# A change to a kernel

A Trainium2 kernel in Tile. Each change is traced through the code before it is run; then its result is given, and at the end why.

## The inputs

From the reference program:

~~~python
D_MODEL = 1024
BATCH = 1
SEQ = 256
DEPTH = 1
D_INNER = D_MODEL
M_WIDTH = D_INNER // 2
M_HEADS = 4
M_HEAD_DIM = M_WIDTH // M_HEADS
H_WIDTH = D_INNER - M_WIDTH
H_GROUPS = 8
HYENA_ORDER = 2
N_DIR = 2
CHUNK = 128
FILTER_EMB = 33
FILTER_HIDDEN = 64
N_SIN = 3
DECAY_TARGET = 1e-2
FAST_DECAY_PCT = 0.3
SLOW_DECAY_PCT = 1.5
D_FF = 4 * D_MODEL
N_GATE = 2 * N_DIR * M_HEADS
EPS = 1e-6
OFF_MQ = 0
OFF_MK = OFF_MQ + M_WIDTH
OFF_HV = OFF_MK + M_WIDTH
OFF_HX1 = OFF_HV + H_WIDTH
OFF_HX2 = OFF_HX1 + H_WIDTH
N_CONV = OFF_HX2 + H_WIDTH
OFF_MV = N_CONV
OFF_MO = OFF_MV + M_WIDTH
OFF_GATE = OFF_MO + M_WIDTH
N_IN = OFF_GATE + N_GATE
MIX_WIDTH = D_MODEL
ATTN_WIDTH = MIX_WIDTH // 2
POOL_WIDTH = MIX_WIDTH - ATTN_WIDTH
N_HEADS = 8
HEAD_DIM = ATTN_WIDTH // N_HEADS
DILATED_BRANCHES = ((128, 1), (512, 4), (2048, 16))
MAX_SPAN = 2048
Q_BLOCK = 128
POOL_WINDOWS = (2, 4, 8, 16)
POOL_GROUP = POOL_WIDTH // len(POOL_WINDOWS)
PEER_HEADS = 8
PEER_NKEYS = 128
N_MOD = 6
def setup_inputs(seed=0):
    out = dict(first_inputs(seed))
    for name, value in second_inputs(seed + 1).items():
        if name != "x":
            out[name + "_2"] = value
    return out
def setup_inputs(seed=0):
    import zlib
    import numpy as np
    out = dict(_drawn_inputs(seed))
    spreads = {}
    factors = {'b_ada_2': 7.25, 'norm1_g_2': 7.321, 'pool_scale_2': 5.168, 'norm2_g_2': 4.818}
    for name, (base, spread) in spreads.items():
        noise = np.random.default_rng([zlib.crc32(name.encode()), seed]).standard_normal(out[name].shape)
        drawn = base * np.exp(spread * noise) if base else spread * noise
        out[name] = __import__('jax').numpy.asarray(drawn.astype(out[name].dtype))
    for name, factor in factors.items():
        out[name] = (out[name] * factor).astype(out[name].dtype)
    return out
~~~

## The kernel

This version passes the check below. Parts that the changes do not touch are left out, as marked.

~~~python
import math
from contextlib import ExitStack
import numpy as np
import concourse.bass as bass
import concourse.tile as tile
from concourse import mybir
F32 = mybir.dt.float32
# ... lines 8 to 13 stand in the diff
S = 256
D = 1024
# ... lines 16 to 21 stand in the diff
        at = 0
        for name, n in (("mix_pre", 8), ("mlp_pre", 8), ("cw0", 20), ("cw1", 20), ("cw2", 20), ("cb", 20),
                        ("ynorm", 8), ("pool_scale", 4), ("c", 8), ("gate_b", 2), ("freq", 3), ("fb", 3),
                        ("norm1", 8)):
            _COLS[name] = (at, at + n)
            at += n
        _COLS["all"] = (0, at)
# ... lines 29 to 33 left out
NKEEP = 384
def kernel_body(tc, A, out):
    nc = tc.nc
    V, SC, G, PE = nc.vector, nc.scalar, nc.gpsimd, nc.tensor
    PS = bass.MemoryType.PSUM
    base, at = {}, 0
    for name, n in CHUNKS:
        base[name] = at
        at += n
    colmap = _cols_layout()
    cmap, at = {}, 0
    for name, n in CONST:
        cmap[name] = (at, at + n)
        at += n
# ... lines 48 to 59 stand in the diff
        nc.sync.dma_start(cols, A["cols"])
        cst = res.tile([128, NKEEP], F32, name="cst")
        nc.sync.dma_start(cst, A["cst"][:, :NKEEP])
        dft = []
        def col(name, i):
            a, _ = colmap[name]
            return cols[:, a + i:a + i + 1]
        def const(name):
            a, b = cmap[name]
            return cst[:, a:b] if b <= NKEEP else dft[0][:, a - NKEEP:b - NKEEP]
        ident = const("ident")
        ones = res.tile([128, 128], F32, name="ones")
# ... lines 72 to 95 left out
        def transposed(src, hi, lo, scale):
            for k in range(8):
                if k % 2 == 0:
                    p = bank()
                q = p[:, (k % 2) * 256:(k % 2) * 256 + 256]
                for t in range(2):
                    PE.transpose(q[:, t * 128:t * 128 + 128], src[t][:, k * 128:k * 128 + 128], ident)
                s, b = scale(k)
                if b is None:
                    if s is None:
                        SC.copy(hi[:, k, :], q)
                        V.tensor_sub(lo[:, k, :], q, hi[:, k, :].bitcast(F32))
                    else:
                        SC.activation(hi[:, k, :], q, AF.Copy, scale=s)
                        V.scalar_tensor_tensor(lo[:, k, :], q, s, hi[:, k, :].bitcast(F32), op0=OP.mult,
                                               op1=OP.subtract)
                else:
                    f = tiny.tile([128, 256], F32, name="tr_f")
                    V.tensor_scalar(f, q, s, b, op0=OP.mult, op1=OP.add)
                    SC.copy(hi[:, k, :], f)
                    V.tensor_sub(lo[:, k, :], f, hi[:, k, :].bitcast(F32))
        def bcast(name, parts=128, pool=res):
            a = A[name]
            n = a.shape[-1]
            t = pool.tile([parts, n], F32, name="bc_" + name)
# ... lines 121 to 148 stand in the diff
            dft.append(p1.tile([128, NCONST - NKEEP], F32, name="dft"))
            nc.sync.dma_start(dft[0], A["cst"][:, NKEEP:])
            wgate = raw.tile([128, 2048], F32, name="raw")
            nc.sync.dma_start(wgate, A["wg"])
            hn = [p1.tile([128, 8, 256], F32R, name="act_" + n) for n in ("hi", "lo")]
            xs = [p1.tile([128, D], F32, name=f"xs{t}") for t in range(2)]
# ... lines 155 to 159 left out
            with ExitStack() as fs:
                p0 = fs.enter_context(tc.tile_pool(name="p0", bufs=1))
# ... lines 162 to 169 left out
                for i in range(3):
# ... lines 171 to 174 left out
                    kk = p0.tile([64, 256], F32, name="kk")
# ... lines 176 to 186 left out
                for o in range(2):
# ... lines 188 to 193 left out
                        kb = p0.tile([128, 512], F32, name="kb")
# ... lines 195 to 203 left out
                    for k in range(2):
                        for nm_, m, src in (("c", "cosf", ev), ("s", "sinf", od)):
                            p = bank()
                            for t in range(2):
                                PE.matmul(p, const(m)[:, t * 256 + k * 128:t * 256 + k * 128 + 128], src[o][t],
                                          start=t == 0, stop=t == 1)
# ... lines 210 to 221 stand in the diff
            SC.activation(ab, ab, AF.Ln, bias=1.0)
            V.scalar_tensor_tensor(gf, gf, 0.0, ab, op0=OP.min, op1=OP.subtract)
            bc, cm = (p1.tile([128, 256], F32, name=n) for n in ("bcum", "cmax"))
            V.memset(bc, 0.0)
            V.memset(cm, 0.0)
            V.tensor_tensor_scan(bc[0:4], gf[0:4], gf[0:4], 0.0, op0=OP.add, op1=OP.bypass)
            V.tensor_tensor_scan(bc[32:36, ::-1], gf[32:36, ::-1], gf[32:36, ::-1], 0.0, op0=OP.add, op1=OP.bypass)
# ... lines 229 to 236 left out
            for st in range(2):
                PE.transpose(p[:, st * 128:st * 128 + 128], av[:, st * 128:st * 128 + 128], ident)
                PE.transpose(p[:, 256 + st * 128:384 + st * 128], nm[:, st * 128:st * 128 + 128], ident)
            aT = p1.tile([128, 2, 36], F32, name="aT")
            enm = p1.tile([128, 2, 36], F32, name="enm")
            pv = p.rearrange("p (a s r) -> p a s r", a=2, s=2)
            V.tensor_copy(aT, pv[:, 0, :, :36])
            SC.activation(enm, pv[:, 1, :, :36], AF.Exp)
# ... lines 245 to 255 stand in the diff
                                           op1=OP.add)
                    V.scalar_tensor_tensor(cv[i][:, :255], p[:, 1:], col("cw2", i), cv[i][:, :255], op0=OP.mult,
                                           op1=OP.add)
                    if i < 8:
                        SC.activation(cv[i], cv[i], AF.Silu)
                        continue
                    g, c = divmod(i - 8, 4)
                    q = bank()
                    for t in range(2):
                        if (g, t) not in tok:
                            tok[g, t] = pb.tile([128, 512], F32, name=f"tok{g}{t}")
                        PE.transpose(q[:, t * 128:t * 128 + 128], cv[i][:, t * 128:t * 128 + 128], ident)
                        SC.copy(tok[g, t][:, c * 128:c * 128 + 128], q[:, t * 128:t * 128 + 128])
# ... lines 269 to 281 stand in the diff
                conv_chunk(j)
            mv = [pb.tile([128, 512], F32, name=f"mv{t}") for t in range(2)]
            mo = [pb.tile([128, 512], F32, name=f"mo{t}") for t in range(2)]
            tok_major("mv", lambda t, p: SC.copy(mv[t], p))
            tok_major("mo", lambda t, p: SC.activation(mo[t], p, AF.Sigmoid))
            psw = {}
            for h in range(4):
                sp = bank()
# ... lines 290 to 292 left out
                for d in range(2):
                    r = h + 32 * d
                    e = bank()
                    sel = ident[:, r:r + 1].to_broadcast([128, 128])
# ... lines 297 to 311 left out
            for t in range(2):
# ... lines 313 to 326 left out
                for d in range(2):
# ... lines 328 to 334 left out
                    for h in range(4):
                        hs = slice(h * 128, h * 128 + 128)
# ... lines 337 to 343 left out
                for h in range(4):
                    hs = slice(h * 128, h * 128 + 128)
# ... lines 346 to 355 left out
            for o in range(2):
                zs = []
                for k in range(2):
# ... lines 359 to 364 left out
                    zc, zn, tmp = (s1.tile([128, 512], F32, name=n) for n in ("zc", "zn", "tmp"))
# ... lines 366 to 368 left out
                    tmp = s1.tile([128, 512], F32, name="tmp")
# ... lines 370 to 384 left out
            for t in range(2):
                sq = s1.tile([128, 512], F32, name="tmp")
                SC.activation(sq, z[t], AF.Square)
                ss = s1.tile([128, 8], F32, name="hss")
                V.tensor_reduce(ss, sq.rearrange("p (g c) -> p g c", g=8), axis=AX.X, op=OP.add)
                rs = s1.tile([128, 8], F32, name="hrs")
                rsqrt(rs, ss, 8, 1.0 / 64)
                V.tensor_mul(yy[t][:, 512:].rearrange("p (h c) -> p h c", h=8),
                             z[t].rearrange("p (h c) -> p h c", h=8), rs[:, :, None].to_broadcast([128, 8, 64]))
            yt = [p1.tile([128, 8, 256], F32R, name="act_" + n) for n in ("hi", "lo")]
            transposed(yy, yt[0], yt[1], lambda k: (col("ynorm", k), None))
# ... lines 396 to 409 stand in the diff
                    r = row_rstd(acc[t], scr[t])
                    for n in range(2):
                        s = slice(n * 512, n * 512 + 512)
                        V.scalar_tensor_tensor(scr[t][:, s], acc[t][n], r, gain[:, s], op0=OP.mult, op1=OP.mult)
# ... lines 414 to 420 stand in the diff
        SC.activation(silc, cols[:, colmap["c"][0]:colmap["c"][1]], AF.Silu)
        mod = pc_.tile([128, 6 * D], F32, name="mod")
        G.memset(mod, 0.0)
        nc.sync.dma_start(mod[0:1, :], A["b_ada"])
        def ada(i):
            k, third = divmod(i, 3)
            r = load("ada", i)
# ... lines 428 to 430 left out
        with ExitStack() as b2:
            p2 = b2.enter_context(tc.tile_pool(name="p2", bufs=1))
            s2 = b2.enter_context(tc.tile_pool(name="s2", bufs=2))
            xs = [p2.tile([128, D], F32, name=f"xs{t}") for t in range(2)]
            hn = [p2.tile([128, 8, 256], F32R, name="act_" + n) for n in ("hi", "lo")]
            for t in range(2):
                r = row_rstd(x[t], xs[t])
                V.tensor_scalar(xs[t], x[t], r, None, op0=OP.mult)
            transposed(xs, hn[0], hn[1], lambda k: (col("mlp_pre", k), None))
# ... lines 440 to 450 stand in the diff
                    hh = s2.tile([128, 256], F32R, name=f"hh{u}")
                    hl = s2.tile([128, 256], F32R, name=f"hl{u}")
# ... lines 453 to 465 stand in the diff
                    ai += 1
# ... lines 467 to 493 stand in the diff
            dbias = p3.tile([128, 8, 384], F32, name="dbias")
            nc.sync.dma_start(dbias, A["dbias"])
# ... lines 496 to 503 stand in the diff
                r = row_rstd(x[t], xs[t])
                V.tensor_scalar(xs[t], x[t], r, None, op0=OP.mult)
# ... lines 506 to 535 stand in the diff
                    for lev in range(g + 1):
                        sh = 1 << lev
                        nx = s3.tile([128, 256], F32, name="win")
                        SC.copy(nx[:, :sh], cur[:, :sh])
# ... lines 540 to 549 left out
            for t in range(2):
                n = 128 * (t + 1)
                ts = slice(t * 128, t * 128 + 128)
                for hp in range(4):
                    po = bank()
                    for u in range(2):
                        h = 2 * hp + u
                        us = slice(64 * u, 64 * u + 64)
                        sp = bank()
# ... lines 559 to 564 left out
                        SC.activation(sc[:, :n], sc[:, :n], AF.Exp, scale=0.125, bias=mx[:, 1:2],
                                      accum_out=mx[:, 2:3])
# ... lines 567 to 570 left out
                        pT = s3.tile([128, 256], F32, name="pT")
                        SC.copy(pT[:, :n], sp[:, 256:256 + n])
                        for st in range(t + 1):
                            PE.matmul(po[us, :128], va[st][:, h * 64:h * 64 + 64], pT[:, st * 128:st * 128 + 128],
                                      start=st == 0, stop=st == t)
                    SC.copy(mt[0][:, hp, ts], po[:, :128])
# ... lines 577 to 691 stand in the diff
def _constants():
    f = np.float32
    k = np.arange(256)
    ang = 2 * np.pi * (k[None, :] + 0.5) * k[:, None] / 512.0
    c, s = np.cos(ang), np.sin(ang)
    fwd = lambda m: m.reshape(2, 128, 256).transpose(1, 0, 2).reshape(128, 512)
    i = np.arange(128)
    le = i[:, None] <= i[None, :]
    parts = {
        "ident": np.eye(128), "cosf": fwd(c), "sinf": fwd(s), "cosi": fwd(c.T / 256.0), "sini": fwd(s.T / 256.0),
        "maskf": np.where(le, 0.0, NEG), "maskb": np.where(le.T, 0.0, NEG),
        "iota16": np.broadcast_to(np.tile(np.arange(16), 16), (128, 256)),
# ... lines 704 to 720 left out
    bias = np.where(ok, np.log(np.where(ok, cnt, 1.0)), 0.0)[None] - np.array(
        [2.0 ** (-(h + 1)) for h in range(8)])[:, None, None] * dl[None]
    bias = np.where(ok[None], bias * 8.0, NEG).astype(f)
    dbias = np.concatenate([bias[:, :128, :128], bias[:, 128:, :]], axis=2).transpose(1, 0, 2)
    return cst, window, zt, icnt, np.ascontiguousarray(dbias)
def kernel(**inputs):
    import concourse.bacc as _bacc
    from concourse.bass_utils import run_bass_kernel_spmd as _run
    I = {k: np.asarray(v) for k, v in inputs.items()}
# ... lines 730 to 770 left out
    w1p = np.zeros((64, 64), f)
    w1p[:33] = I["filt_w1"]
    hyf = np.concatenate([zt, w1p, I["filt_w2"], I["filt_w3"], I["filt_w4"]], axis=1)
    arrays = {
        "x": I["x"].reshape(2, 128, 1024), "cols": cols, "cst": cst, "ws": ws, "wg": wg, "hyf": hyf,
        "window": window, "filt_bias": I["filt_bias"].reshape(1, 1024), "b_ada": I["b_ada_2"],
# ... lines 777 to 783 stand in the diff
    args = {k: nc.dram_tensor("in_" + k, v.shape, mybir.dt.from_np(v.dtype), kind="ExternalInput").ap()
            for k, v in arrays.items()}
    out = nc.dram_tensor("out_0_dram", (1, 256, 1024), F32, kind="ExternalOutput").ap()
# ... lines 787 to 790 left out
~~~

## The check

Each version is built for the chip and then run in the instruction-level simulator with its race detector on. The run must end, and the outputs must be finite and agree with the reference within bounds. A version can fail by a data race, a semaphore race, a deadlock, NaN or inf, wrong values, a read of memory that it has not written, or a refusal by the build. The simulator fills memory that was never written with NaN and refuses most reads of bytes that still belong to an earlier tile. Tile gives a tile its slot at its first write; tiles of one tag take their slots in the order in which the code first writes them, while other ready work may be reordered; a deadlock over slots is found when the kernel is built.

## Change 1, to the kernel above

~~~diff
--- before.py
+++ after.py
@@ -8,6 +8,7 @@
 F32R = mybir.dt.float32r
 I32 = mybir.dt.int32
 U32 = mybir.dt.uint32
+BF = mybir.dt.bfloat16
 AF = mybir.ActivationFunctionType
 OP = mybir.AluOpType
 AX = mybir.AxisListType
@@ -16,6 +17,10 @@
 EPS = 1e-6
 MAGIC = 12582912.0
 NEG = -1e30
+ND = 192
+NG = 256 - ND
+NBLK = 128
+LEAD = 80
 _COLS = {}
 def _cols_layout():
     if not _COLS:
@@ -48,12 +53,15 @@
     NCONST = at
     with ExitStack() as top:
         res = top.enter_context(tc.tile_pool(name="res", bufs=1))
+        htp = top.enter_context(tc.tile_pool(name="htp", bufs=1))
         tiny = top.enter_context(tc.tile_pool(name="tiny", bufs=2))
+        xstack = ExitStack()
+        xp = xstack.enter_context(tc.tile_pool(name="xp", bufs=1))
         ptr = top.enter_context(tc.tile_pool(name="ptr", bufs=4, space=PS))
         pacc = top.enter_context(tc.tile_pool(name="pacc", bufs=1, space=PS))
         def bank():
             return ptr.tile([128, 512], F32, name="bank")
-        x = [res.tile([128, D], F32, name=f"x{t}") for t in range(2)]
+        x = [xp.tile([128, D], F32, name=f"x{t}") for t in range(2)]
         for t in range(2):
             nc.sync.dma_start(x[t], A["x"][t])
         cols = res.tile([128, colmap["all"][1]], F32, name="cols")
@@ -121,28 +129,40 @@
             nc.sync.dma_start(t, bass.AP(tensor=a.tensor, offset=a.offset, ap=[[0, parts], [1, n]]))
             return t
         streams = ExitStack()
-        raw = streams.enter_context(tc.tile_pool(name="raw", bufs=5, side="right"))
-        whl = streams.enter_context(tc.tile_pool(name="whl", bufs=2, side="right"))
+        raw = streams.enter_context(tc.tile_pool(name="raw", bufs=3, side="right"))
+        whl = streams.enter_context(tc.tile_pool(name="whl", bufs=3, side="right"))
         def load(name, i):
             r = raw.tile([128, 2048], F32, name="raw")
             nc.sync.dma_start(r, A["ws"][base[name] + i])
             return r
-        def split(r, n=2048):
-            h = whl.tile([128, 2048], F32R, name="whi")
-            l = whl.tile([128, 2048], F32R, name="wlo")
-            for j in range(0, n, 1024):
-                SC.copy(h[:, j:j + 1024], r[:, j:j + 1024])
-                V.tensor_sub(l[:, j:j + 1024], r[:, j:j + 1024], h[:, j:j + 1024].bitcast(F32))
+        def split(r, half, eng=V):
+            h = whl.tile([128, 1024], F32R, name="whi")
+            l = whl.tile([128, 1024], F32R, name="wlo")
+            src = r[:, half * 1024:half * 1024 + 1024]
+            SC.copy(h, src)
+            eng.tensor_sub(l, src, h.bitcast(F32))
             return h, l
+        def chunk(r):
+            hs = [split(r, 0), split(r, 1)]
+            def at(c, n):
+                h, l = hs[c // 1024]
+                c %= 1024
+                return h[:, c:c + n], l[:, c:c + n]
+            return at
         def mm3(o, lh, ll, rh, rl, start, stop):
             PE.matmul(o, ll, rh, start=start, stop=False)
             PE.matmul(o, lh, rl, start=False, stop=False)
             PE.matmul(o, lh, rh, start=False, stop=stop)
-        def chan_major(o, w, off, act):
-            h, l = w
+        def chan_pair(w, act, n=256):
+            ps = [bank(), bank()]
             for k in range(8):
-                s = slice(k * 256 + off, k * 256 + off + 128)
-                mm3(o, h[:, s], l[:, s], act[0][:, k, :], act[1][:, k, :], k == 0, k == 7)
+                for u in range(2):
+                    c = 0
+                    for hi, lo in act:
+                        m = hi.shape[-1]
+                        mm3(ps[u][:, c:c + m], *w(k * 256 + u * 128, 128), hi[:, k, :], lo[:, k, :], k == 0, k == 7)
+                        c += m
+            return [p[:, :256] for p in ps]
         with ExitStack() as b1:
             p1 = b1.enter_context(tc.tile_pool(name="p1", bufs=1))
             s1 = b1.enter_context(tc.tile_pool(name="s1", bufs=2))
@@ -210,12 +230,10 @@
                             spec[o, k, nm_] = p1.tile([128, 512], F32, name=f"sp{o}{k}{nm_}")
                             SC.copy(spec[o, k, nm_], p)
             pb = b1.enter_context(tc.tile_pool(name="pb", bufs=1))
-            wgs = split(wgate)
+            wgs = chunk(wgate)
             gi, gf = (p1.tile([128, 256], F32, name="g" + n) for n in "if")
-            for j, dst in enumerate((gi, gf)):
-                p = bank()
-                chan_major(p[:, :256], wgs, j * 128, hn)
-                SC.activation(dst, p[:, :256], AF.Identity, bias=col("gate_b", j))
+            for j, (dst, p) in enumerate(zip((gi, gf), chan_pair(wgs, [hn]))):
+                SC.activation(dst, p, AF.Identity, bias=col("gate_b", j))
             ab = s1.tile([128, 256], F32, name="ab")
             V.scalar_tensor_tensor(ab, gf, -1.0, gf, op0=OP.mult, op1=OP.max)
             SC.activation(ab, ab, AF.Exp, scale=-1.0)
@@ -245,11 +263,9 @@
             cv = {}
             tok = {}
             def conv_chunk(j):
-                w = split(load("conv", j))
-                for u in range(2):
+                w = chunk(load("conv", j))
+                for u, p in enumerate(chan_pair(w, [hn])):
                     i = 2 * j + u
-                    p = bank()[:, :256]
-                    chan_major(p, w, u * 128, hn)
                     cv[i] = pb.tile([128, 256], F32, name=f"cv{i}") if i < 8 else s1.tile([128, 256], F32, name="cvh")
                     SC.activation(cv[i], p, AF.Identity, scale=col("cw1", i), bias=col("cb", i))
                     V.scalar_tensor_tensor(cv[i][:, 1:], p[:, :255], col("cw0", i), cv[i][:, 1:], op0=OP.mult,
@@ -269,13 +285,13 @@
             def tok_major(name, evac):
                 ps = [pacc.tile([128, 512], F32, name=f"acc{t}") for t in range(2)]
                 for c in range(2):
-                    h, l = split(load(name, c))
+                    w = chunk(load(name, c))
                     for kk in range(4):
                         k = 4 * c + kk
                         for t in range(2):
                             s = slice(t * 128, t * 128 + 128)
-                            w = slice(kk * 512, kk * 512 + 512)
-                            mm3(ps[t], hn[0][:, k, s], hn[1][:, k, s], h[:, w], l[:, w], k == 0, k == 7)
+                            ww = w(kk * 512, 512)
+                            mm3(ps[t], hn[0][:, k, s], hn[1][:, k, s], *ww, k == 0, k == 7)
                 for t in range(2):
                     evac(t, ps[t])
             for j in range(4):
@@ -396,14 +412,14 @@
             def out_proj(name, act):
                 acc = [[pacc.tile([128, 512], F32, name=f"acc{2 * t + n}") for n in range(2)] for t in range(2)]
                 for c in range(4):
-                    h, l = split(load(name, c))
+                    w = chunk(load(name, c))
                     for kk in range(2):
                         k = 2 * c + kk
                         for t in range(2):
                             s = slice(t * 128, t * 128 + 128)
                             for n in range(2):
-                                w = slice(kk * 1024 + n * 512, kk * 1024 + n * 512 + 512)
-                                mm3(acc[t][n], act[0][:, k, s], act[1][:, k, s], h[:, w], l[:, w], k == 0, k == 7)
+                                ww = w(kk * 1024 + n * 512, 512)
+                                mm3(acc[t][n], act[0][:, k, s], act[1][:, k, s], *ww, k == 0, k == 7)
                 return acc
             def add_normed(acc, gain, scr):
                 for t in range(2):
@@ -414,7 +430,8 @@
                     V.tensor_add(x[t], x[t], scr[t])
             xs = [p1.tile([128, D], F32, name=f"xs{t}") for t in range(2)]
             add_normed(out_proj("wout", yt), bcast("norm_mix_post", pool=p1), xs)
-        late = top.enter_context(tc.tile_pool(name="late", bufs=1))
+        rstack = ExitStack()
+        rowp = rstack.enter_context(tc.tile_pool(name="rowp", bufs=1))
         cond = ExitStack()
         pc_ = cond.enter_context(tc.tile_pool(name="pc", bufs=1))
         silc = pc_.tile([128, 8], F32, name="silc")
@@ -440,11 +457,9 @@
             acc = [[pacc.tile([128, 512], F32, name=f"acc{2 * t + n}") for n in range(2)] for t in range(2)]
             ai = 0
             for c in range(16):
-                w1 = split(load("w1", c))
+                w1 = chunk(load("w1", c))
                 hs = []
-                for u in range(2):
-                    p = bank()[:, :256]
-                    chan_major(p, w1, u * 128, hn)
+                for u, p in enumerate(chan_pair(w1, [hn])):
                     rl = s2.tile([128, 256], F32, name="relu")
                     SC.activation(rl, p, AF.Relu)
                     V.scalar_tensor_tensor(rl, p, 0.0, rl, op0=OP.max, op1=OP.mult)
@@ -453,13 +468,13 @@
                     SC.copy(hh, rl)
                     V.tensor_sub(hl, rl, hh.bitcast(F32))
                     hs.append((hh, hl))
-                h, l = split(load("w2", c))
+                w = chunk(load("w2", c))
                 for kk in range(2):
                     for t in range(2):
                         s = slice(t * 128, t * 128 + 128)
                         for n in range(2):
-                            w = slice(kk * 1024 + n * 512, kk * 1024 + n * 512 + 512)
-                            mm3(acc[t][n], hs[kk][0][:, s], hs[kk][1][:, s], h[:, w], l[:, w],
+                            ww = w(kk * 1024 + n * 512, 512)
+                            mm3(acc[t][n], hs[kk][0][:, s], hs[kk][1][:, s], *ww,
                                 c == 0 and kk == 0, c == 15 and kk == 1)
                 while ai < 24 and ai < (c + 1) * 1.6:
                     ada(ai)
@@ -467,27 +482,30 @@
             add_normed(acc, bcast("norm_mlp_post", pool=p2), xs)
         rows = {}
         def mod_row(i, name):
-            t = late.tile([128, D], F32, name="row_" + name)
+            t = rowp.tile([128, D], F32, name="row_" + name)
             for n in range(2):
                 p = bank()
                 PE.matmul(p, ones, mod[:, i * D + n * 512:i * D + n * 512 + 512], start=True, stop=True)
                 SC.copy(t[:, n * 512:n * 512 + 512], p)
             rows[name] = t
-        mcol = late.tile([128, 16], F32, name="mcol")
+        mcol = res.tile([128, 24], F32, name="mcol")
         p = bank()
-        for i in range(16):
-            PE.matmul(p[:, i:i + 1], mod[:, i * 128:i * 128 + 128], ones[:, 0:1], start=True, stop=True)
+        for i in range(24):
+            c = (i if i < 16 else 24 + i) * 128
+            PE.matmul(p[:, i:i + 1], mod[:, c:c + 128], ones[:, 0:1], start=True, stop=True)
+        V.tensor_copy(mcol[:, 16:24], p[:, 16:24])
         V.tensor_copy(mcol[:, 0:8], p[:, 0:8])
         V.scalar_tensor_tensor(mcol[:, 8:16], p[:, 8:16], 1.0, cols[:, colmap["norm1"][0]:colmap["norm1"][1]],
                                op0=OP.add, op1=OP.mult)
-        for i, name in ((2, "g1"), (3, "sh2"), (4, "sc2"), (5, "g2")):
+        for i, name in ((2, "g1"), (3, "sh2"), (4, "sc2")):
             mod_row(i, name)
         norm2 = bcast("norm2_g", pool=pc_)
         V.scalar_tensor_tensor(rows["sc2"], rows["sc2"], 1.0, norm2, op0=OP.add, op1=OP.mult)
         cond.close()
-        h2 = [late.tile([128, D], F32, name=f"h2_{t}") for t in range(2)]
-        eid = [late.tile([128, 128], I32, name=f"eid{t}") for t in range(2)]
-        gate = [late.tile([128, 128], F32, name=f"gate{t}") for t in range(2)]
+        hTd = [htp.tile([128, 8, ND], F32R, name="hTd_" + n) for n in ("hi", "lo")]
+        hTg = [htp.tile([128, 8, NG], F32R, name="hTg_" + n) for n in ("hi", "lo")]
+        h2dup = htp.tile([128, D], F32, name="h2dup")
+        xkeep = [tc.dram_tile([128, D], F32, name=f"xkeep{t}") for t in range(2)]
         with ExitStack() as b3:
             p3 = b3.enter_context(tc.tile_pool(name="p3", bufs=1))
             s3 = b3.enter_context(tc.tile_pool(name="s3", bufs=2))
@@ -496,8 +514,7 @@
             icnt = bcast("icnt", pool=p3)
             poolw = p3.tile([128, 4, 128], F32, name="poolw")
             nc.sync.dma_start(poolw, A["pool_w"])
-            skT = p3.tile([128, 2, 128], F32, name="skT")
-            nc.sync.dma_start(skT, A["subkeys"])
+            h2 = [p3.tile([128, D], F32, name=f"h2_{t}") for t in range(2)]
             xs = h2
             hn = [p3.tile([128, 8, 256], F32R, name="act_" + n) for n in ("hi", "lo")]
             for t in range(2):
@@ -506,30 +523,26 @@
             transposed(xs, hn[0], hn[1], lambda k: (mcol[:, 8 + k:9 + k], mcol[:, k:k + 1]))
             qk = [p3.tile([128, 256], F32, name=f"qk{i}") for i in range(8)]
             for j in range(4):
-                w = split(load("qkvu", j))
-                for u in range(2):
-                    p = bank()[:, :256]
-                    chan_major(p, w, u * 128, hn)
+                w = chunk(load("qkvu", j))
+                for u, p in enumerate(chan_pair(w, [hn])):
                     SC.copy(qk[2 * j + u], p)
             va = [p3.tile([128, 512], F32, name=f"va{t}") for t in range(2)]
             ps = [pacc.tile([128, 512], F32, name=f"acc{t}") for t in range(2)]
             for c in range(2):
-                h, l = split(load("qkvu", 4 + c))
+                w = chunk(load("qkvu", 4 + c))
                 for kk in range(4):
                     k = 4 * c + kk
                     for t in range(2):
                         s = slice(t * 128, t * 128 + 128)
-                        w = slice(kk * 512, kk * 512 + 512)
-                        mm3(ps[t], hn[0][:, k, s], hn[1][:, k, s], h[:, w], l[:, w], k == 0, k == 7)
+                        ww = w(kk * 512, 512)
+                        mm3(ps[t], hn[0][:, k, s], hn[1][:, k, s], *ww, k == 0, k == 7)
             for t in range(2):
                 SC.copy(va[t], ps[t])
             mt = [p3.tile([128, 8, 256], F32R, name="mt_" + n) for n in ("hi", "lo")]
             for j in range(2):
-                w = split(load("qkvu", 6 + j))
-                for u in range(2):
+                w = chunk(load("qkvu", 6 + j))
+                for u, p in enumerate(chan_pair(w, [hn])):
                     g = 2 * j + u
-                    p = bank()[:, :256]
-                    chan_major(p, w, u * 128, hn)
                     uu = s3.tile([128, 256], F32, name="uu")
                     SC.copy(uu, p)
                     cur = uu
@@ -577,115 +590,278 @@
                     V.tensor_sub(mt[1][:, hp, ts], po[:, :128], mt[0][:, hp, ts].bitcast(F32))
             acc = [[pacc.tile([128, 512], F32, name=f"acc{2 * t + n}") for n in range(2)] for t in range(2)]
             for c in range(4):
-                h, l = split(load("wout2", c))
+                w = chunk(load("wout2", c))
                 for kk in range(2):
                     k = 2 * c + kk
                     for t in range(2):
                         s = slice(t * 128, t * 128 + 128)
                         for n in range(2):
-                            w = slice(kk * 1024 + n * 512, kk * 1024 + n * 512 + 512)
-                            mm3(acc[t][n], mt[0][:, k, s], mt[1][:, k, s], h[:, w], l[:, w], k == 0, k == 7)
+                            ww = w(kk * 1024 + n * 512, 512)
+                            mm3(acc[t][n], mt[0][:, k, s], mt[1][:, k, s], *ww, k == 0, k == 7)
             for t in range(2):
                 for n in range(2):
                     s = slice(n * 512, n * 512 + 512)
                     V.tensor_mul(xs[t][:, s], acc[t][n], rows["g1"][:, s])
                 V.tensor_add(x[t], x[t], xs[t])
+                nc.scalar.dma_start(xkeep[t], x[t])
                 r = row_rstd(x[t], xs[t])
                 V.scalar_tensor_tensor(h2[t], x[t], r, rows["sc2"], op0=OP.mult, op1=OP.mult)
                 V.tensor_add(h2[t], h2[t], rows["sh2"])
-            ht = [p3.tile([128, 8, 256], F32R, name="act_" + n) for n in ("hi", "lo")]
-            transposed(h2, ht[0], ht[1], lambda k: (None, None))
-            scores = [p3.tile([128, 16, 128], F32, name=f"scores{t}") for t in range(2)]
+            for k in range(8):
+                p = bank()
+                for t in range(2):
+                    PE.transpose(p[:, t * 128:t * 128 + 128], h2[t][:, k * 128:k * 128 + 128], ident)
+                for (hi, lo), q in ((hTd, p[:, :ND]), (hTg, p[:, ND:256])):
+                    SC.copy(hi[:, k, :], q)
+                    V.tensor_sub(lo[:, k, :], q, hi[:, k, :].bitcast(F32))
+            for a in (0, 64):
+                V.tensor_copy(h2dup[a:a + 64], h2[1][64:128])
+        rstack.close()
+        xstack.close()
+        with ExitStack() as b4:
+            lp = b4.enter_context(tc.tile_pool(name="lp", bufs=1))
+            wk = b4.enter_context(tc.tile_pool(name="wk", bufs=2))
+            tl = lp.tile([128, LEAD, ND], F32, name="tl")
+            th = lp.tile([128, NBLK - LEAD, ND], F32, name="th")
+            IT, JT = (lp.tile([128, ND], BF, name=n) for n in ("IT", "JT"))
+            GP = lp.tile([128, 3, ND], BF, name="GP")
+            gidx = lp.tile([128, NG], I32, name="gidx")
+            gG, aG, wG = (lp.tile([128, NG], F32, name=n) for n in ("gG", "aG", "wG"))
+            ident2 = lp.tile([128, NG], F32, name="ident2")
+            V.tensor_add(ident2, ident[:, 0:64], ident[:, 64:128])
+            iotaj = lp.tile([128, 128, 4], BF, name="iotaj")
+            G.iota(iotaj, pattern=[[1, 128], [0, 4]], base=0, channel_multiplier=0,
+                   allow_small_or_imprecise_dtypes=True)
+            tks = ExitStack()
+            tk = tks.enter_context(tc.tile_pool(name="tk", bufs=1, side="right"))
+            iota16 = tk.tile([128, 16, 16], BF, name="iota16")
+            G.iota(iota16, pattern=[[1, 16], [0, 16]], base=0, channel_multiplier=0,
+                   allow_small_or_imprecise_dtypes=True)
+            skT = tk.tile([128, 2, 128], F32, name="skT")
+            nc.sync.dma_start(skT, A["subkeys"])
+            sc1 = tk.tile([128, 16, 128], F32, name="sc1")
+            sc0 = [pacc.tile([128, 512], F32, name=f"acc{i}") for i in range(4)]
             for j in range(8):
-                w = split(load("wq", j))
-                sp = bank()
-                for u in range(2):
-                    p = bank()[:, :256]
-                    chan_major(p, w, u * 128, ht)
-                    qt = s3.tile([128, 256], F32, name="qt")
+                ps = chan_pair(chunk(load("wq", j)), [hTd, hTg])
+                for u, p in enumerate(ps):
+                    qt = tk.tile([128, 256], F32, name=f"qt{u}")
                     SC.copy(qt, p)
-                    for t in range(2):
-                        PE.matmul(sp[:, t * 256 + u * 128:t * 256 + u * 128 + 128], qt[:, t * 128:t * 128 + 128],
-                                  skT[:, u, :], start=True, stop=True)
-                for t in range(2):
-                    V.tensor_copy(scores[t][:, 2 * j:2 * j + 2, :],
-                                  sp[:, t * 256:t * 256 + 256].rearrange("p (u n) -> p u n", u=2))
-            iota16 = const("iota16").rearrange("p (a b) -> p a b", a=16)
+                    c = 2 * j + u
+                    PE.matmul(sc0[c // 4][:, (c % 4) * 128:(c % 4) * 128 + 128], qt[:, :128], skT[:, u, :],
+                              start=True, stop=True)
+                    sp = bank()
+                    PE.matmul(sp[:, :128], qt[:, 128:], skT[:, u, :], start=True, stop=True)
+                    SC.copy(sc1[:, c, :], sp[:, :128])
+            def score(t, c):
+                return sc1[:, c, :] if t else sc0[c // 4][:, (c % 4) * 128:(c % 4) * 128 + 128]
             def top16(vals, idx, src, n):
-                tmp = s3.tile([128, 256], F32, name="tk_tmp")
+                tmp = tk.tile([128, 128], F32, name="tk_tmp")
                 V.max(vals[:, 0:8], src)
                 V.max_index(idx[:, 0:8], vals[:, 0:8], src)
                 V.match_replace(tmp[:, :n], vals[:, 0:8], src, -3e38)
                 V.max(vals[:, 8:16], tmp[:, :n])
                 V.max_index(idx[:, 8:16], vals[:, 8:16], tmp[:, :n])
-            def retrieve(t, h):
-                sv = s3.tile([128, 2, 16], F32, name="sv")
-                si = s3.tile([128, 2, 16], U32, name="si")
+            def retrieve(t):
+                sv = tk.tile([128, 8, 2, 16], F32, name="sv")
+                si = tk.tile([128, 8, 2, 16], U32, name="si")
+                for h in range(8):
+                    for u in range(2):
+                        top16(sv[:, h, u], si[:, h, u], score(t, 2 * h + u), 128)
+                        yield
+                sif = tk.tile([128, 8, 2, 16], BF, name="sif")
+                V.tensor_copy(sif, si)
+                cand = tk.tile([128, 8, 112], F32, name="cand")
+                V.tensor_add(cand[:, :, :64].rearrange("p h (a b) -> p h a b", a=4),
+                             sv[:, :, 0, 0:4, None].to_broadcast([128, 8, 4, 16]),
+                             sv[:, :, 1, None, :].to_broadcast([128, 8, 4, 16]))
+                V.tensor_add(cand[:, :, 64:].rearrange("p h (a b) -> p h a b", a=12),
+                             sv[:, :, 0, 4:16, None].to_broadcast([128, 8, 12, 4]),
+                             sv[:, :, 1, None, 0:4].to_broadcast([128, 8, 12, 4]))
+                yield
+                tv = tk.tile([128, 8, 16], F32, name="tv")
+                tp = tk.tile([128, 8, 16], U32, name="tp")
+                for h in range(8):
+                    top16(tv[:, h], tp[:, h], cand[:, h], 112)
+                    yield
+                z = tk.tile([128, 8], F32, name="gz")
+                ge = tk.tile([128, 8, 16], F32, name="ge")
+                V.tensor_sub(ge, tv, tv[:, :, 0:1].to_broadcast([128, 8, 16]))
+                SC.activation(ge, ge, AF.Exp)
+                V.tensor_reduce(z, ge, axis=AX.X, op=OP.add)
+                V.reciprocal(z, z)
+                gate = tk.tile([128, 128], F32, name="gate")
+                V.tensor_mul(gate.rearrange("p (h s) -> p h s", h=8), ge, z[:, :, None].to_broadcast([128, 8, 16]))
+                yield
+                tpf = tp.rearrange("p h s -> p (h s)")
+                q = tk.tile([128, 4, 128], U32, name="q")
+                V.tensor_scalar(q[:, 0], tpf, 4, None, op0=OP.logical_shift_right)
+                V.tensor_scalar(q[:, 1], tpf, 2, None, op0=OP.logical_shift_right)
+                V.tensor_scalar(q[:, 2], tpf, 15, None, op0=OP.bitwise_and)
+                V.tensor_scalar(q[:, 3], tpf, 3, None, op0=OP.bitwise_and)
+                qf = tk.tile([128, 4, 128], F32, name="qf")
+                V.tensor_copy(qf, q)
+                m = tk.tile([128, 128], F32, name="m")
+                V.tensor_scalar(m, tpf, 64.0, None, op0=OP.is_ge)
+                ab = tk.tile([128, 2, 128], BF, name="ab")
+                d = tk.tile([128, 128], F32, name="d")
+                for u, off in ((0, -12.0), (1, 0.0)):
+                    V.scalar_tensor_tensor(d, qf[:, 2 * u + 1], off, qf[:, 2 * u], op0=OP.add, op1=OP.subtract)
+                    V.tensor_mul(d, d, m)
+                    V.tensor_add(ab[:, u], d, qf[:, 2 * u])
+                yield
+                sel = tk.tile([128, 2, 128], F32, name="sel")
                 for u in range(2):
-                    top16(sv[:, u], si[:, u], scores[t][:, 2 * h + u, :], 128)
-                sif = s3.tile([128, 2, 16], F32, name="sif")
-                V.tensor_copy(sif, si)
-                cand = s3.tile([128, 16, 16], F32, name="cand")
-                V.tensor_add(cand, sv[:, 0, :, None].to_broadcast([128, 16, 16]),
-                             sv[:, 1, None, :].to_broadcast([128, 16, 16]))
-                tv = s3.tile([128, 16], F32, name="tv")
-                tp = s3.tile([128, 16], U32, name="tp")
-                top16(tv, tp, cand.rearrange("p a b -> p (a b)"), 256)
-                ab = s3.tile([128, 2, 16], U32, name="ab")
-                V.tensor_scalar(ab[:, 0], tp, 4, None, op0=OP.logical_shift_right)
-                V.tensor_scalar(ab[:, 1], tp, 15, None, op0=OP.bitwise_and)
-                abf = s3.tile([128, 2, 16], F32, name="abf")
-                V.tensor_copy(abf, ab)
-                sel = s3.tile([128, 2, 16], F32, name="sel")
-                for u in range(2):
-                    oh = s3.tile([128, 16, 16], F32, name="oh")
-                    V.tensor_tensor(oh, abf[:, u, :, None].to_broadcast([128, 16, 16]), iota16, op=OP.is_equal)
-                    V.tensor_mul(oh, oh, sif[:, u, None, :].to_broadcast([128, 16, 16]))
-                    V.tensor_reduce(sel[:, u], oh, axis=AX.X, op=OP.add)
-                V.scalar_tensor_tensor(eid[t][:, h * 16:h * 16 + 16], sel[:, 0], 128.0, sel[:, 1], op0=OP.mult,
-                                       op1=OP.add)
-                z = s3.tile([128, 4], F32, name="gz")
-                V.tensor_scalar(z[:, 0:1], tv[:, 0:1], -1.0, None, op0=OP.mult)
-                e = s3.tile([128, 16], F32, name="ge")
-                SC.activation(e, tv, AF.Exp, bias=z[:, 0:1], accum_out=z[:, 1:2])
-                V.reciprocal(z[:, 2:3], z[:, 1:2])
-                V.tensor_scalar(gate[t][:, h * 16:h * 16 + 16], e, z[:, 2:3], None, op0=OP.mult)
+                    oh = tk.tile([128, 8, 16, 16], BF, name="oh")
+                    V.tensor_tensor(oh, ab[:, u].rearrange("p (h s) -> p h s", h=8)[:, :, None, :].to_broadcast(
+                        [128, 8, 16, 16]), iota16[:, None, :, :].to_broadcast([128, 8, 16, 16]), op=OP.is_equal)
+                    V.tensor_mul(oh, oh, sif[:, :, u, :, None].to_broadcast([128, 8, 16, 16]))
+                    yield
+                    V.tensor_reduce(sel[:, u].rearrange("p (h s) -> p h s", h=8), oh.rearrange("p h a s -> p h s a"),
+                                    axis=AX.X, op=OP.add)
+                    yield
+                if t == 1:
+                    ef = tk.tile([128, 128], F32, name="d")
+                    V.scalar_tensor_tensor(ef, sel[:, 0], 128.0, sel[:, 1], op0=OP.mult, op1=OP.add)
+                    for a in (0, 64):
+                        V.tensor_copy(gidx[a:a + 64], ef[64:128, a:a + 64])
+                        V.tensor_copy(gG[a:a + 64], gate[64:128, a:a + 64])
+                p = bank()
+                for i, src in enumerate((sel[:, 0], sel[:, 1], gate)):
+                    PE.transpose(p[:, i * 128:i * 128 + 128], src, ident)
+                n = 128 if t == 0 else ND - 128
+                c = slice(t * 128, t * 128 + n)
+                V.tensor_copy(IT[:, c], p[:, 0:n])
+                V.tensor_copy(JT[:, c], p[:, 128:128 + n])
+                gt = tk.tile([128, 128], F32, name="m")[:, :n]
+                V.tensor_copy(gt, p[:, 256:256 + n])
+                for i in range(3):
+                    V.tensor_copy(GP[:, i, c], gt)
+                    if i < 2:
+                        V.tensor_sub(gt, gt, GP[:, i, c])
+                yield
+            blocks = {"ut": A["ut"], "v": A["v"].rearrange("(b p) d -> p b d", p=128)}
+            def stream(name, i, eng):
+                if i % 2 == 0:
+                    r = raw.tile([128, 2048], F32, name="raw")
+                    nc.sync.dma_start(r.rearrange("p (b c) -> p b c", b=2), blocks[name][:, i:i + 2, :])
+                    stream.r = r
+                return split(stream.r, i % 2, eng)
+            def expert_in(i, eng):
+                h, l = stream("ut", i, eng)
+                p = bank()[:, :ND]
+                for k in range(8):
+                    s = slice(k * 128, k * 128 + 128)
+                    mm3(p, h[:, s], l[:, s], hTd[0][:, k, :], hTd[1][:, k, :], k == 0, k == 7)
+                if i < LEAD:
+                    SC.activation(tl[:, i, :], p, AF.Gelu)
+                else:
+                    ga = wk.tile([128, ND], F32, name="ga")
+                    SC.activation(ga, p, AF.Gelu)
+                    V.tensor_mul(th[:, i - LEAD, :], th[:, i - LEAD, :], ga)
+            def scatter(t0):
+                oj, oi = (wk.tile([128, 128, 4], BF, name=n) for n in ("oj", "oi"))
+                c = slice(t0, t0 + 4)
+                V.tensor_tensor(oj, JT[:, None, c].to_broadcast([128, 128, 4]), iotaj, op=OP.is_equal)
+                V.tensor_tensor(oi, IT[:, None, c].to_broadcast([128, 128, 4]), iotaj, op=OP.is_equal)
+                og = []
+                for i in range(3):
+                    o = wk.tile([128, 128, 4], BF, name=f"og{i}")
+                    V.tensor_mul(o, oi, GP[:, i, None, c].to_broadcast([128, 128, 4]))
+                    og.append(o)
+                p = bank()
+                for t in range(4):
+                    for i in range(3):
+                        PE.matmul(p[:, t * 128:t * 128 + 128], oj[:, :, t], og[i][:, :, t], start=i == 0, stop=i == 2)
+                pv = p.rearrange("p (t i) -> p i t", t=4)
+                SC.copy(th[:, :, c], pv[:, LEAD:, :])
+                V.tensor_mul(tl[:, :, c], tl[:, :, c], pv[:, :LEAD, :])
+            def lo_eng(i):
+                return G if i % 2 else V
+            work = [g for t in (1, 0) for g in (retrieve(t),)]
+            def steps():
+                for g in work:
+                    yield from g
+            todo = steps()
+            for i in range(LEAD):
+                expert_in(i, lo_eng(i))
+                next(todo, None)
+            for _ in todo:
+                pass
+            tks.close()
+            gps = ExitStack()
+            gp = gps.enter_context(tc.tile_pool(name="gp", bufs=2, side="right"))
+            def gather(name, r):
+                u = gp.tile([128, D], F32, name="g_" + name)
+                G.indirect_dma_start(out=u, out_offset=None, in_=A[name],
+                                     in_offset=bass.IndirectOffsetOnAxis(ap=gidx[:, r:r + 1], axis=0))
+                return u
+            def gather_in(r):
+                u = gather("u", r)
+                scr = gp.tile([128, D], BF, name="scr", bufs=1)
+                V.tensor_tensor_reduce(scr, u, h2dup, op0=OP.mult, op1=OP.add, scale=1.0, scalar=0.0,
+                                       accum_out=aG[:, r:r + 1])
+                if r % 4 == 3:
+                    c = slice(r - 3, r + 1)
+                    SC.activation(wG[:, c], aG[:, c], AF.Gelu)
+                    V.tensor_mul(wG[:, c], wG[:, c], gG[:, c])
+            gi_ = 0
+            for i in range(LEAD, NBLK):
+                scatter((i - LEAD) * 4)
+                expert_in(i, G if i % 3 else V)
+                if i % 2:
+                    gather_in(gi_)
+                    gi_ += 1
+            y = [pacc.tile([128, 512], F32, name=f"acc{i}") for i in range(4)]
+            zb = wk.tile([128, 512], BF, name="zb", bufs=1)
+            V.memset(zb, 0.0)
+            for i in range(4):
+                PE.matmul(y[i], zb[:, :128], zb, start=True, stop=False, skip_group_check=True)
+            def gather_out(r):
+                v = gather("v", r)
+                dw = wk.tile([128, NG], F32, name="dw")
+                SC.activation(dw, ident2, AF.Copy, scale=wG[:, r:r + 1])
+                for dc in range(8):
+                    c = (dc % 2) * 256 + ND
+                    PE.matmul(y[dc // 2][:, c:c + NG], v[:, dc * 128:dc * 128 + 128], dw, start=False, stop=False,
+                              skip_group_check=True)
+            go_ = 0
+            for i in range(NBLK):
+                h, l = stream("v", i, lo_eng(i))
+                w = tl[:, i, :] if i < LEAD else th[:, i - LEAD, :]
+                whi = wk.tile([128, ND], F32R, name="wh")
+                wlo = wk.tile([128, ND], F32R, name="wl")
+                SC.copy(whi, w)
+                V.tensor_sub(wlo, w, whi.bitcast(F32))
+                for dc in range(8):
+                    c = (dc % 2) * 256
+                    s = slice(dc * 128, dc * 128 + 128)
+                    o = y[dc // 2][:, c:c + ND]
+                    for a, b in ((l, whi), (h, wlo), (h, whi)):
+                        PE.matmul(o, a[:, s], b, start=False, stop=False, skip_group_check=True)
+                if gi_ < NG:
+                    gather_in(gi_)
+                    gi_ += 1
+                while go_ < min(NG, i // 2 + 1):
+                    gather_out(go_)
+                    go_ += 1
+            gps.close()
+            streams.close()
+            fin_p = b4.enter_context(tc.tile_pool(name="fin", bufs=1, side="right"))
+            fin = bcast("final_g", pool=fin_p)
+            yS = fin_p.tile([128, 8, 256], F32, name="yS")
+            for dc in range(8):
+                SC.activation(yS[:, dc, :], y[dc // 2][:, (dc % 2) * 256:(dc % 2) * 256 + 256], AF.Copy,
+                              scale=mcol[:, 16 + dc:17 + dc])
             for t in range(2):
-                for h in range(8):
-                    retrieve(t, h)
-        streams.close()
-        with ExitStack() as b4:
-            uvp = b4.enter_context(tc.tile_pool(name="uvp", bufs=12))
-            s4 = b4.enter_context(tc.tile_pool(name="s4", bufs=4))
-            p4 = b4.enter_context(tc.tile_pool(name="p4", bufs=1))
-            fin = bcast("final_g", pool=p4)
-            for t in range(2):
-                y = [pacc.tile([128, 512], F32, name=f"acc{2 * t + n}") for n in range(2)]
-                act = p4.tile([128, 128], F32, name=f"act{t}")
-                scr = p4.tile([128, D], F32, name="scr")
-                for s0 in range(0, 128, 4):
-                    uv = []
-                    for s in range(s0, s0 + 4):
-                        u = uvp.tile([128, 2048], F32, name="uv")
-                        G.indirect_dma_start(out=u, out_offset=None, in_=A["uv"],
-                                             in_offset=bass.IndirectOffsetOnAxis(ap=eid[t][:, s:s + 1], axis=0))
-                        V.tensor_tensor_reduce(scr, u[:, :1024], h2[t], op0=OP.mult, op1=OP.add, scale=1.0,
-                                               scalar=0.0, accum_out=act[:, s:s + 1])
-                        uv.append(u)
-                    w = s4.tile([128, 4], F32, name="w")
-                    SC.activation(w, act[:, s0:s0 + 4], AF.Gelu)
-                    V.tensor_mul(w, w, gate[t][:, s0:s0 + 4])
-                    for i in range(4):
-                        dg = s4.tile([128, 128], F32, name="dg")
-                        SC.activation(dg, ident, AF.Copy, scale=w[:, i:i + 1])
-                        for n in range(2):
-                            PE.matmul(y[n], dg, uv[i][:, 1024 + n * 512:1536 + n * 512], start=s0 + i == 0,
-                                      stop=s0 + i == 127)
-                o = p4.tile([128, D], F32, name="o")
+                o = fin_p.tile([128, D], F32, name=f"o{t}")
+                nc.sync.dma_start(o, xkeep[t])
                 for n in range(2):
+                    p = bank()
+                    for c in range(4):
+                        PE.transpose(p[:, c * 128:c * 128 + 128], yS[:, 4 * n + c, t * 128:t * 128 + 128], ident)
                     s = slice(n * 512, n * 512 + 512)
-                    V.tensor_mul(o[:, s], y[n], rows["g2"][:, s])
-                V.tensor_add(o, o, x[t])
+                    V.tensor_add(o[:, s], o[:, s], p)
+                scr = fin_p.tile([128, D], F32, name="scr")
                 r = row_rstd(o, scr)
                 V.scalar_tensor_tensor(o, o, r, fin, op0=OP.mult, op1=OP.mult)
                 nc.sync.dma_start(out[0, t * 128:t * 128 + 128, :], o)
@@ -777,7 +953,8 @@
         "norm_mix_post": I["norm_mix_post"].reshape(1, -1), "norm_mlp_post": I["norm_mlp_post"].reshape(1, -1),
         "norm2_g": I["norm2_g_2"], "final_g": I["final_g_2"].reshape(1, -1), "dbias": dbias, "icnt": icnt,
         "pool_w": I["pool_w_2"][0].transpose(1, 0, 2), "subkeys": I["peer_subkeys_2"][0].transpose(2, 0, 1),
-        "uv": np.concatenate([I["peer_u_2"][0], I["peer_v_2"][0]], axis=1),
+        "u": I["peer_u_2"][0], "v": I["peer_v_2"][0],
+        "ut": I["peer_u_2"][0].reshape(128, 128, 8, 128).transpose(3, 0, 2, 1).reshape(128, 128, 1024),
     }
     arrays = {k: np.ascontiguousarray(v) for k, v in arrays.items()}
     nc = _bacc.Bacc("TRN2", target_bir_lowering=False, num_devices=1)
~~~

### Trace

1. Hunks, in order.
 - Constants: `BF`, `ND = 192`, `NG = 64`, `NBLK`, `LEAD = 80`.
 - Pools: new `htp`; `x` moves to `xp`, closed later by `xstack`.
 - Streams: `raw` 5 to 3 slots, `whl` tiles halved to 1024 columns with 3 slots; `split` per half, `chunk` returns an accessor.
 - `chan_major` becomes `chan_pair`: two PSUM banks, a loop over k, then u, then the entries of `act`.
 - Gate, conv, `tok_major`, `out_proj`, MLP, qkvu and wout2 are rewritten to the new accessors.
 - `late` becomes `rowp`; `mcol` has 24 columns; row g2 is removed.
 - The transposed h2 is kept as `hTd` (192 tokens) and `hTg` (64 tokens); `h2dup`; x is spilled to DRAM `xkeep`.
 - b4 is rewritten: scores in `sc0` and `sc1`, retrieval generator, dense experts, scatter, gathers, output in four accumulators, final transpose.
 - Host: `u`, `v`, `ut` replace `uv`.

2. `split` and slots. A chunk makes two whi and two wlo tiles. With `bufs=3`, the second chunk's first half takes slot 2 and its second half takes slot 0. Slot 0 is released by the previous chunk's readers of columns 0 to 1023. Those readers depend on nothing later. In the MLP, `w1` uses two slots, and `w2`'s second half waits for w1's first half, whose readers were already issued. No cycle follows.

3. Chunk indexing. `chan_pair` asks for `w(k * 256 + u * 128, 128)`: k=0 gives 0 and 128 in half 0, k=3 ends at 1024, k=4 starts half 1, k=7,u=1 gives 1920 to 2048. `w(kk * 512, 512)` and `w(kk * 1024 + n * 512, 512)` never cross 1024 either. This closes.

4. `chan_pair` with one activation, `[hn]`: m=256, c=0. Bank ps[0] gets k=0 with start on the first of three matmuls, then k=1 to 7 without start. Bank ps[1] does the same. The two are interleaved, but they are separate tiles, and each of these PSUM tiles, [128, 512] in F32, fills one bank. Each bank holds one group, so all seven former users of `chan_major` except wq sum correctly.

5. `chan_pair(chunk(load("wq", j)), [hTd, hTg])`. The inner lines are `for hi, lo in act: m = hi.shape[-1]`, then `mm3(ps[u][:, c:c + m], ..., k == 0, k == 7)`.
 For u=0, k=0:
 - hTd writes columns 0 to 191: start=True, then two adds. Bits for 0 to 191 are set.
 - hTg writes columns 192 to 255 of the same bank, its first matmul with start=True.
 Is the second start confined to its own columns? The Trainium skill's PSUM page says no: a start clears the written bits of the whole 2 KiB bank over the written quadrants, while the data stays. The weights have 128 columns, so all four quadrants are cleared. After it, bits 0 to 191 are clear and 192 to 255 set.
 For u=0, k=1: hTd's `PE.matmul(o, ll, rh, start=start, stop=False)` has start=False on clear bits, so it overwrites the k=0 sum. The next two matmuls add, and hTg adds onto its own k=0 sum, still marked.
 Middle trip k=4 and last trip k=7: all bits set, everything adds. The result is q over k=1..7 for tokens 0 to 191, and q over k=0..7 for tokens 192 to 255. Matmuls complete in program order, so no schedule restores the lost term.

6. Does anything restore it? `return [p[:, :256] for p in ps]` is followed by `SC.copy(qt, p)`, then products with `skT`. No addition of a k=0 term occurs. The same happens for both u and all eight j. The first 128 model columns are absent from every query head of 192 tokens.
 Does it matter? `sc0` (tokens 0 to 127) and the first 64 rows of `sc1` carry these scores into `top16`, so different experts and different gates are chosen. One eighth of the contraction is far above float rounding, and every value remains finite.

7. `sc0` itself: four 128-column groups per bank, each `start=True, stop=True`. Each is a single matmul, so clearing the others' bits does not touch their data. Reads by `V.max` are of data only. This closes.

8. `hTd`, `hTg`: `p[:, :ND]` and `p[:, ND:256]` cover 256 columns of a bank filled by two transposes. Nothing is missing.

9. Host `ut` has shape 128 × 128 × 1024: partition = d within block, then block i, then (k, expert). `blocks[name][:, i:i + 2, :]` gives 2048 values, and slice k*128 matches `h[:, s]`. `v` rearranged `(b p) d -> p b d` puts expert j on partitions. Expert id i*128+j agrees with `tl[:, i, :]`.

10. Candidates: 4×16 plus 12×4 gives 112. For p ≥ 64, the row is p/4 − 12 and the column p & 3; at p=64 that gives 4 and 0, since 16−12=4. For the second, `qf[3]` is p & 3 only if the mask is 3; the op is bitwise_and with 3, so it is right.

11. Order in `tl` and `th`: `expert_in(0..79)` writes tl before scatter multiplies it. The 48 scatters at `(i - LEAD) * 4` run t0 = 0 to 188, covering 192 tokens. `scatter` at i=80 writes only four columns of `th`, and `expert_in(80, ...)` then reads `th[:, 0, :]` over all 192. Is this a read of unwritten memory? `SC.copy(th[:, :, c], pv[:, LEAD:, :])` for t0=0 wrote columns 0 to 3; `V.tensor_mul(th[:, i - LEAD, :], th[:, i - LEAD, :], ga)` reads columns 4 to 191 of block 80. No other writer of `th` is printed. The next scatter then overwrites columns 4 to 7 of that block with the bare coefficients, without the GELU factor. So this is a read of never-written bytes, certain on every schedule.

12. Step 11 checked against loop nesting: `for i in range(LEAD, NBLK): scatter((i - LEAD) * 4); expert_in(i, ...)` has both calls in one body. Only one scatter precedes `expert_in(80)`. Program order fixes the dependencies Tile tracks: the multiply depends on the t0=0 copy only, and the t0=4 copy must follow the multiply. The unwritten read stands.

13. Remaining places. `y`: a zero matmul starts each full bank, and all later matmuls use start=False, so the two column groups per bank are safe. `gidx` and `gG` copies move partitions 64..127 to both halves; each output has 64 partitions. `gather_in`: 24 run in the middle loop and 40 more follow, and `gather_out(i // 2)` trails them. Space: lp 102,528, wk 16,384, raw plus whl 49,152, tk 31,264 and htp 20,480 bytes come to 219,808, above 208 KiB if wk, whose tiles are all written after tk closes, is reserved while tk is open. Whether it is reserved then is builder behaviour that the printed lines do not settle.

14. Weighing. By the PSUM page, the wq bits give finite wrong scores. The `th` read comes while the kernel runs, before any output is compared, and touches bytes without a writer, which the simulator fills with NaN or guards as an earlier tile's. The region may overlap p3 and rows of earlier pools, so leftover bytes also count as foreign. The forecast is that the run stops at the first `th` multiply, with the wrong q sums behind it and an early refusal for space as the alternative.

Verdict before the run: it reads memory that it has not written, or goes out of bounds (chance of passing: 3 in 100).

### Result

The version was refused by the build.

~~~text
ValueError: Not enough space for pool "tk" with 30.53125 kb per partition, max_allocated=0 in MemoryType.SB. There was 18.84375 kb per partition left
  Pool allocated at kernel.py:636
  line 965, in kernel: kernel_body(tc, args, out)
  line 54, in kernel_body: with ExitStack() as top:
~~~

## Trying a fix

The message refuses pool "tk": 30.53125 kb asked, 18.84375 kb left, so 11.6875 kb is missing. Step 13 left open whether wk is reserved then. The change opens wk before tk, and its tiles come to 16,384 bytes, 16 kb: 7,680 bytes in two slots plus zb's 1,024. Only blocks from LEAD on, scatter and the output loop write them, all after `tks.close()`. Opening wk there leaves 34.84375 kb for tk and shrinks no tile. Two further faults of the change need mending. Step 5's wq sums lose k=0, because hTg's start clears hTd's bits; putting the act loop outside k finishes one group before the next starts. Step 11's `th` product reads columns not yet scattered; all 48 scatters must precede the blocks from LEAD on.

~~~diff
--- before.py
+++ after.py
@@ -156,11 +156,11 @@
         def chan_pair(w, act, n=256):
             ps = [bank(), bank()]
-            for k in range(8):
-                for u in range(2):
-                    c = 0
-                    for hi, lo in act:
-                        m = hi.shape[-1]
+            c = 0
+            for hi, lo in act:
+                m = hi.shape[-1]
+                for k in range(8):
+                    for u in range(2):
                         mm3(ps[u][:, c:c + m], *w(k * 256 + u * 128, 128), hi[:, k, :], lo[:, k, :], k == 0, k == 7)
-                        c += m
+                c += m
             return [p[:, :256] for p in ps]
         with ExitStack() as b1:
@@ -621,5 +621,4 @@
         with ExitStack() as b4:
             lp = b4.enter_context(tc.tile_pool(name="lp", bufs=1))
-            wk = b4.enter_context(tc.tile_pool(name="wk", bufs=2))
             tl = lp.tile([128, LEAD, ND], F32, name="tl")
             th = lp.tile([128, NBLK - LEAD, ND], F32, name="th")
@@ -789,4 +788,5 @@
                 pass
             tks.close()
+            wk = b4.enter_context(tc.tile_pool(name="wk", bufs=2))
             gps = ExitStack()
             gp = gps.enter_context(tc.tile_pool(name="gp", bufs=2, side="right"))
@@ -808,4 +808,5 @@
             for i in range(LEAD, NBLK):
                 scatter((i - LEAD) * 4)
+            for i in range(LEAD, NBLK):
                 expert_in(i, G if i % 3 else V)
                 if i % 2:
~~~

With wk opened later, tk fits with 4.3125 kb over. After tk closes, wk takes 16 kb and gp 18 kb of the same 34.84375 kb, which leaves 0.84375 kb. Each wq bank then holds one open group at a time, and `th` is complete before it is multiplied. The remaining risk lies in code that has never run: the accumulators y are read although no matmul into them has stop=True, and the gathers and retrieval are untested. A pass is likelier than not. Chance of passing: 77 in 100.

The patched version passed the check.

The pass confirms the three mends together; none was tested alone, and the patched version was not run on a chip. For the check, the later `wk` cures the refusal. The patch gives up alternating scatters with experts. "Only blocks from LEAD on, scatter and the output loop" omits `V.memset(zb, 0.0)` between the loops. "All 48 scatters must precede" holds for a multiply over all 192 columns. Code that multiplies each column only after its scatter, and keeps the GELU values of the others until then, could still alternate.

## Why change 1 failed

A pool claims its space from its entry until it closes, whenever its tiles are first written, and all pools open together must fit. Before the change `streams.close()` stood ahead of `b4`, and the retrieval temporaries lay in `s3`, so no such pile of pools arose.

A start clears the written bits of its bank over the quadrants written, so it must not come while another group there still has matmuls to add. One group can end before the next starts, or only the first matmul issued there carries a start and the groups keep to disjoint columns, as with the zero matmul of `y`. `chan_major` gave each bank one group. A product over whole rows of `th` likewise needs every column written first; the old kernel had no `th`.

On a chip. The build refuses this version, so no program exists and nothing reaches a chip.

The trace in hindsight. Step 13 had the deciding sum, 219,808 bytes against about 208 KiB, and set it aside: "Whether it is reserved then is builder behaviour". The refusal settles that `wk` is. The sum also left out `res` and `tiny`, which only deepen the shortage. Step 14 then ranked the refusal as an alternative, although a refused build precedes any run.

Step 4 says "all seven former users"; six calls of `chan_major` are printed, five besides wq.

The faults of steps 5 and 11 follow from the code, but no run reached them unmended. The patched version finishes one `act` entry's k loop before the next and runs all 48 scatters before `expert_in(80, ...)`.

To carry over. When a change adds nested tile pools, add up in bytes every pool open at the innermost pool's entry, including one whose tiles are first written only after that pool closes. A total over the limit comes before any fault that needs a run.
